# A change to a kernel

A Trainium2 kernel in Tile. Each change is traced through the code before it is run; then its result is given, and at the end why.

## The inputs

From the reference program:

~~~python
D_MODEL = 1024
BATCH = 1
SEQ = 512
DEPTH = 2
MEM_LEN = 256
HEAD_DIM = 64
N_SB_HEADS = 8
N_FOX_HEADS = 8
N_MEM_HEADS = 4
MEM_HEAD_DIM = 128
SB_W = N_SB_HEADS * HEAD_DIM
FOX_W = N_FOX_HEADS * HEAD_DIM
MEM_W = N_MEM_HEADS * MEM_HEAD_DIM
N_BRANCH = 3
IN_W = 3 * SB_W + 3 * FOX_W + N_FOX_HEADS + MEM_W
D_FF = ((8 * D_MODEL // 3 + 127) // 128) * 128
Q_BLOCK = 128
RMS_EPS = 1e-6
kernel_name = 'hybrid_sb_fox_mem_macaron'
_drawn_inputs = setup_inputs
def setup_inputs(seed: int = 0) -> dict:
    key = jax.random.key(seed)
    ks = jax.random.split(key, 32)
    L = DEPTH
    def w(k, shape, fan_in):
        return jax.random.normal(k, shape, jnp.float32) * (fan_in ** -0.5)
    def gain(k, shape):
        return 1.0 + 0.05 * jax.random.normal(k, shape, jnp.float32)
    return {
        'x': jax.random.normal(ks[0], (BATCH, SEQ, D_MODEL), jnp.float32),
        'mem': jax.random.normal(ks[1], (BATCH, MEM_LEN, D_MODEL), jnp.float32),
        'ffn1_pre_g': gain(ks[2], (L, D_MODEL)),
        'ffn1_post_g': gain(ks[3], (L, D_MODEL)),
        'ffn1_w_gate': w(ks[4], (L, D_MODEL, D_FF), D_MODEL),
        'ffn1_w_up': w(ks[5], (L, D_MODEL, D_FF), D_MODEL),
        'ffn1_w_down': w(ks[6], (L, D_FF, D_MODEL), D_FF),
        'mix_pre_g': gain(ks[7], (L, D_MODEL)),
        'mix_post_g': gain(ks[8], (L, D_MODEL)),
        'w_in': w(ks[9], (L, D_MODEL, IN_W), D_MODEL),
        'b_forget': 2.0 + 0.5 * jax.random.normal(ks[10], (L, N_FOX_HEADS), jnp.float32),
        'mem_norm_g': gain(ks[11], (D_MODEL,)),
        'w_mem_kv': w(ks[12], (L, D_MODEL, 2 * MEM_W), D_MODEL),
        'w_gate': w(ks[13], (L, D_MODEL, N_BRANCH * D_MODEL), D_MODEL),
        'b_gate': 0.02 * jax.random.normal(ks[14], (L, N_BRANCH * D_MODEL), jnp.float32),
        'w_br_sb': w(ks[15], (L, SB_W, D_MODEL), SB_W),
        'w_br_fox': w(ks[16], (L, FOX_W, D_MODEL), FOX_W),
        'w_br_mem': w(ks[17], (L, MEM_W, D_MODEL), MEM_W),
        'w_out': w(ks[18], (L, D_MODEL, D_MODEL), D_MODEL),
        'ffn2_pre_g': gain(ks[19], (L, D_MODEL)),
        'ffn2_post_g': gain(ks[20], (L, D_MODEL)),
        'ffn2_w_gate': w(ks[21], (L, D_MODEL, D_FF), D_MODEL),
        'ffn2_w_up': w(ks[22], (L, D_MODEL, D_FF), D_MODEL),
        'ffn2_w_down': w(ks[23], (L, D_FF, D_MODEL), D_FF),
    }
def setup_inputs(seed=0):
    import zlib
    import numpy as np
    out = dict(_drawn_inputs(seed))
    spreads = {}
    factors = {'mem_norm_g': 5.854, 'b_gate': 7.169}
    for name, (base, spread) in spreads.items():
        noise = np.random.default_rng([zlib.crc32(name.encode()), seed]).standard_normal(out[name].shape)
        drawn = base * np.exp(spread * noise) if base else spread * noise
        out[name] = __import__('jax').numpy.asarray(drawn.astype(out[name].dtype))
    for name, factor in factors.items():
        out[name] = (out[name] * factor).astype(out[name].dtype)
    return out
~~~

## The kernel

This version passes the check below. Parts that the changes do not touch are left out, as marked.

~~~python
import math
from contextlib import ExitStack
import concourse.bass as bass
import concourse.tile as tile
from concourse import mybir
from concourse.masks import make_identity
from concourse._compat import with_exitstack
F32 = mybir.dt.float32
F32R = mybir.dt.float32r
BF16 = mybir.dt.bfloat16
AF = mybir.ActivationFunctionType
ALU = mybir.AluOpType
AX = mybir.AxisListType
PSUM = bass.MemoryType.PSUM
P = 128
EPS = 1e-6
@with_exitstack
def kernel_body(
    ctx: ExitStack,
    tc: tile.TileContext,
    x: bass.AP,
    mem: bass.AP,
# ... lines 23 to 45 left out
):
    nc = tc.nc
    _, S, D = x.shape
    M = mem.shape[1]
    L = w_in.shape[0]
    NT = S // P
    ND = D // P
    MT = M // P
    HD = 64
    NP = 4
    NH = 8
    HEAD_ROWS = ((slice(0, HD), slice(HD, P), 0), (slice(HD, P), slice(0, HD), 1))
    NMH = 4
    FF_CHUNKS = (6, 8, 8)
    TRI = (0, 512, 896, 1152)
    TRIW = 1408
    QLO = (0, 128, 256, 256)
    cst = ctx.enter_context(tc.tile_pool(name="cst", bufs=1))
    sb = ctx.enter_context(tc.tile_pool(name="sb", bufs=1))
    ps = ctx.enter_context(tc.tile_pool(name="ps", bufs=1, space=PSUM))
    nc.scalar.preload_act_table_set("natural_log_exp_and_others")
    ident = cst.tile([P, P], F32, name="ident")
    make_identity(nc, ident)
    ident16 = cst.tile([P, P], BF16, name="ident16")
    mean_w = cst.tile([P, P], F32, name="mean_w")
    nc.vector.memset(mean_w[:], 1.0 / D)
    eps_t = cst.tile([P, 1], F32, name="eps_t")
    nc.vector.memset(eps_t[:], EPS)
    one_t = cst.tile([P, 1], F32, name="one_t")
    nc.vector.memset(one_t[:], 1.0)
    negones = cst.tile([P, P], F32R, name="negones")
    negtri = cst.tile([P, P], F32R, name="negtri")
    causal16 = cst.tile([P, P], BF16, name="causal16")
    strict16 = cst.tile([P, P], BF16, name="strict16")
    sel = cst.tile([104, NH], F32, name="sel")
    def tmp(name):
        return sb.tile([P, S], F32, tag="f32t", bufs=5, name=name)
    BUFS = {"u": 4, "v": 6, "q": 2, "k": 2, "o": 8, "tri": 2, "raw": 2, "rs": 1, "wh": 4, "wl": 4, "f": 4}
    def stile(shape, tag, name, dt=F32R):
        return sb.tile(shape, dt, tag=tag, bufs=BUFS[tag], name=name)
    def blk(tag, name):
        return stile([P, 2, S], tag, name)
    def pbank(tag, name):
        return ps.tile([P, S], F32, tag=tag, bufs=4, name=name)
    gain_srcs = (ffn1_pre_g, ffn1_post_g, mix_pre_g, mix_post_g, ffn2_pre_g, ffn2_post_g)
    LD = L * ND
    gains = cst.tile([P, 6, L, ND], F32, name="gains")
    memg = cst.tile([P, ND], F32, name="memg")
    nbgate = cst.tile([P, L, 3 * ND], F32, name="nbgate")
    bfor = cst.tile([104, L], F32, name="bfor")
    vec0 = cst.tile([LD, P], F32, name="vec0")
    nc.sync.dma_start(vec0[:], gain_srcs[0].rearrange("l (d p) -> (l d) p", p=P))
    def first_gain():
        pt = pbank("z", "vec0_t")
        nc.tensor.transpose(pt[:, 0:LD], vec0[:], ident[0:LD, 0:LD])
        nc.scalar.copy(gains[:, 0].rearrange("p l d -> p (l d)"), pt[:, 0:LD])
    def vectors():
        vecs, n = tmp("vecs"), 5 * LD + ND
        for i in range(1, 6):
            nc.gpsimd.dma_start(vecs[(i - 1) * LD:i * LD, 0:P], gain_srcs[i].rearrange("l (d p) -> (l d) p", p=P))
        nc.gpsimd.dma_start(vecs[5 * LD:n, 0:P], mem_norm_g.rearrange("(d p) -> d p", p=P))
        nc.gpsimd.dma_start(vecs[0:3 * LD, P:2 * P], b_gate.rearrange("l (d p) -> (l d) p", p=P))
        yield 0.0
        pt = pbank("z", "vecs_t")
        nc.tensor.transpose(pt[:, 0:n], vecs[0:n, 0:P], ident[0:n, 0:n])
        nc.tensor.transpose(pt[:, P:P + 3 * LD], vecs[0:3 * LD, P:2 * P], ident[0:3 * LD, 0:3 * LD])
        for i in range(1, 6):
            nc.scalar.mul(gains[:, i].rearrange("p l d -> p (l d)"), pt[:, (i - 1) * LD:i * LD],
                          0.5 if i in (1, 5) else 1.0)
        nc.scalar.copy(memg[:], pt[:, 5 * LD:n])
        nc.scalar.mul(nbgate[:].rearrange("p l d -> p (l d)"), pt[:, P:P + 3 * LD], -1.0)
        yield 0.2
    def more_constants():
        nc.vector.tensor_copy(ident16[:], ident[:])
        t0 = tmp("c0")
        nc.vector.memset(t0[:, :P], -1.0)
        nc.vector.tensor_copy(negones[:], t0[:, :P])
        nc.gpsimd.affine_select(out=t0[:, P:2 * P], in_=t0[:, :P], pattern=[[-1, P]], compare_op=ALU.is_ge,
                                fill=0.0, base=0, channel_multiplier=1)
        nc.vector.tensor_copy(negtri[:], t0[:, P:2 * P])
        nc.vector.memset(t0[:, 2 * P:3 * P], 0.0)
        nc.gpsimd.affine_select(out=t0[:, 3 * P:], in_=t0[:, 2 * P:3 * P], pattern=[[-1, P]], compare_op=ALU.is_ge,
                                fill=-1e30, base=0, channel_multiplier=1)
        nc.vector.tensor_copy(causal16[:], t0[:, 3 * P:])
        nc.gpsimd.affine_select(out=t0[:, 3 * P:], in_=t0[:, 2 * P:3 * P], pattern=[[1, P]], compare_op=ALU.is_gt,
                                fill=-1e30, base=0, channel_multiplier=-1)
        nc.vector.tensor_copy(strict16[:], t0[:, 3 * P:])
        t1 = tmp("c1")
        nc.vector.memset(t1[:104, :8], 0.0)
        for c in (0, 32, 64, 96):
            nc.vector.tensor_scalar(t1[c:c + 8, :8], ident[c:c + 8, c:c + 8], -1.0, None, ALU.mult)
        nc.vector.tensor_copy(sel[:], t1[:104, :8])
        nc.vector.memset(bfor[:], 0.0)
        with nc.allow_non_contiguous_dma(reason="small vectors"):
            for c in (0, 32, 64, 96):
                nc.gpsimd.dma_start(bfor[c:c + 8, :], b_forget.rearrange("l h -> h l"))
    HALVES = (slice(0, S // 2), slice(S // 2, S))
    FULL = slice(0, S)
    def halves_of(c):
        return [h for h in HALVES if c.start <= h.start < c.stop]
    def split(h_ap, l_ap, src, scale=None):
        if scale is None:
            nc.scalar.copy(h_ap, src)
            nc.vector.tensor_tensor(l_ap, src, h_ap.bitcast(F32), ALU.subtract)
        else:
            nc.scalar.activation(h_ap, src, AF.Copy, scale=scale)
            nc.vector.scalar_tensor_tensor(l_ap, src, scale, h_ap.bitcast(F32), ALU.mult, ALU.subtract)
    def log1p_exp(t, z, bias=0.0):
        nc.scalar.activation(t, z, AF.Exp, bias=bias)
        nc.vector.tensor_scalar(t, t, 2.0 ** 62, None, ALU.min)
        nc.scalar.activation(t, t, AF.Ln, bias=one_t[:t.shape[0]])
    def sigmoid_neg(t, z, bias):
        log1p_exp(t, z, bias=bias)
        nc.vector.scalar_tensor_tensor(t, z, bias, t, ALU.add, ALU.max)
        nc.scalar.activation(t, t, AF.Exp, scale=-1.0)
    def mm3(pt, lh, ll, rh, rl, start, stop, free=False):
        nc.tensor.matmul(pt, lh, rh, start=start, stop=False, skip_group_check=free)
        nc.tensor.matmul(pt, lh, rl, start=False, stop=False, skip_group_check=free)
        nc.tensor.matmul(pt, ll, rh, start=False, stop=stop, skip_group_check=free)
    def gemm(pt, units, m, act, ks=None):
        last = sum(un.nk for un in units) - 1
        for un in units:
            for k in range(un.nk):
                kk = un.k0 + k
                if ks is not None and kk not in ks:
                    continue
                c = slice(m * P, (m + 1) * P)
                ah, al = act(kk)
                mm3(pt, un.h[:, k, c], un.l[:, k, c], ah, al, kk == 0, kk == last)
                yield 3 * pt.shape[1] * PE_US
    def pair_act(ts):
        return lambda k, c=FULL: (ts[k // 2][:, k % 2, 0, c], ts[k // 2][:, k % 2, 1, c])
    def list_act(ts):
        return lambda k, c=FULL: (ts[k][:, 0, c], ts[k][:, 1, c])
    PE_US = 1 / 2370.0
    class Unit:
        def __init__(self, src, k0, nk, c0, ncol, name, scale=None):
            self.tags = ("wh", "wl")
            self.src, self.k0, self.nk, self.c0, self.ncol, self.name, self.scale = src, k0, nk, c0, ncol, name, scale
            self.h = None
        def load(self):
            if self.h is not None:
                return
            shape = [P, self.nk, self.ncol]
            raw = stile(shape, "raw", "raw_" + self.name, F32)
# ... lines 191 to 198 left out
            split(self.h, self.l, raw[:], scale=self.scale)
    def wpair(src, ktiles, c0, name, scale=None):
        return [Unit(src, k, min(4, ktiles - k), c0, 256, f"{name}_{k}", scale) for k in range(0, ktiles, 4)]
    class Queue:
        AHEAD = 4
        def __init__(self):
            self.jobs, self.at, self.gen, self.hold = [], 0, None, False
        def add(self, units, run):
            self.jobs.append((units, run))
            return len(self.jobs)
        def step(self, limit):
            while True:
                if self.gen is None:
                    if self.at >= limit:
                        return None
                    for un in self.jobs[self.at][0]:
                        un.load()
                    if not self.hold:
                        self.load_ahead()
                    self.gen = self.jobs[self.at][1]()
# ... lines 219 to 222 left out
        def load_ahead(self, n=AHEAD):
            ahead, i = 0, self.at + 1
            while i < len(self.jobs) and ahead < n:
                for un in self.jobs[i][0]:
                    un.load()
                    ahead += 1
                i += 1
            self.hold = False
        def until(self, n):
            while self.step(n) is not None:
                pass
        def weave(self, chain, limit, later=None):
            t = 0.0
            for kind, us_ in chain:
# ... lines 237 to 239 left out
                if kind == "open":
                    limit = later
                    continue
                if kind == "load":
                    self.load_ahead(us_)
                    continue
                ready = t + us_
                while t < ready:
                    dt = self.step(limit)
                    t = ready if dt is None else t + dt
    Q = Queue()
    def newton_rstd(r, nt, ms):
        nc.scalar.activation(r, ms, AF.Ln, bias=eps_t[:])
        nc.scalar.activation(r, r, AF.Exp, scale=-0.5)
        nc.vector.scalar_tensor_tensor(nt, ms, EPS, r, ALU.add, ALU.mult)
        nc.vector.scalar_tensor_tensor(nt, nt, -0.5, r, ALU.mult, ALU.mult)
        nc.vector.scalar_tensor_tensor(r, nt, 1.5, r, ALU.add, ALU.mult)
    class Norm:
        def __init__(self, name, tag=None):
            self.name, self.last = name, {}
            self.acc = stile([P, S], tag, "acc_" + name, F32) if tag else tmp("acc_" + name)
        def square(self, d, src, c):
            if d == 0:
                nc.scalar.square(self.acc[:, c], src)
                return
            sq = tmp(f"sq_{self.name}_{d}_{c.start}")
            nc.scalar.square(sq[:, c], src)
            self.accumulate(d, sq[:, c], c)
        def square2(self, i, src, c):
            n = c.stop - c.start
            sq = tmp(f"sq_{self.name}_{i}_{c.start}")
            s2 = sq[:, :2 * n].rearrange("p (e q) -> p e q", e=2)
            nc.scalar.square(s2, src)
            if i == 0:
                nc.gpsimd.tensor_tensor(self.acc[:, c], s2[:, 0], s2[:, 1], ALU.add)
            else:
                for e in range(2):
                    self.accumulate(2 * i + e, s2[:, e], c)
        def accumulate(self, d, sq, c):
            if d == ND - 1:
                self.last[c.start] = sq
            else:
                nc.gpsimd.tensor_tensor(self.acc[:, c], self.acc[:, c], sq, ALU.add)
        def rstd(self, c):
            pt = pbank("z", f"ms_{self.name}_{c.start}")
            nc.tensor.matmul(pt[:, c], mean_w[:], self.acc[:, c], start=True, stop=False)
            nc.tensor.matmul(pt[:, c], mean_w[:], self.last[c.start], start=False, stop=True)
            r = self.acc[:, c]
            newton_rstd(r, tmp(f"nt_{self.name}_{c.start}")[:, c], pt[:, c])
            return r.unsqueeze(1).broadcast_to([P, 2, c.stop - c.start])
    hT = []
    hsave = nc.dram_tensor("hsave", (ND // 2, P, 2, S), F32, kind="Internal").ap()
    def new_h(name):
        hT[:] = [stile([P, 2, S], "o", f"h{name}_{i}", F32) for i in range(ND // 2)]
    def new_f(name):
        return [stile([P, 2, S], "f", f"{name}_{i}", F32) for i in range(ND // 2)]
    class Sub:
        def __init__(self, name, g_post, g_pre, deferred=False):
            self.name, self.g_post, self.g_pre, self.deferred = name, g_post, g_pre, deferred
            self.us, self.turned = [], {}
        def begin(self):
            self.fs, self.nrm = new_f("f" + self.name), Norm("f" + self.name)
        def gained(self, d, c):
            f = self.fs[d // 2][:, d % 2]
            for h in halves_of(c):
                self.nrm.square(d, f[:, h], h)
            nc.scalar.activation(f[:, c], f[:, c], AF.Copy, scale=self.g_post[:, d:d + 1])
        def alloc(self):
            if not self.us:
                self.nxt = Norm("h" + self.name, "rs" if self.deferred else None)
                self.us = [stile([P, 2, 2, S], "u", f"us_{self.name}_{i}") for i in range(ND // 2)]
        def pre_h(self, i, c):
            for e in range(2):
                nc.scalar.activation(self.us[i][:, e, 0, c], hT[i][:, e, c], AF.Copy,
                                     scale=self.g_pre[:, 2 * i + e:2 * i + e + 1])
        def pre_l(self, i, c):
            for e in range(2):
                nc.vector.scalar_tensor_tensor(self.us[i][:, e, 1, c], hT[i][:, e, c],
                                               self.g_pre[:, 2 * i + e:2 * i + e + 1],
                                               self.us[i][:, e, 0, c].bitcast(F32), ALU.mult, ALU.subtract)
        def residual(self, c):
            r = self.nrm.rstd(c)
            yield ("pe", 0.9)
            yield ("wait", W_R0)
            if not self.deferred and c == HALVES[1]:
                self.nxt.rstd(HALVES[0])
                yield ("pe", 0.9)
            for i in range(ND // 2):
                f, h = self.fs[i][:, :, c], hT[i][:, :, c]
                nc.vector.tensor_tensor(f, f, r, ALU.mult)
                nc.vector.tensor_tensor(h, h, f, ALU.add)
                if self.deferred:
                    self.pre_h(i, c)
                    if i > 0:
                        self.pre_l(i - 1, c)
                        self.nxt.square2(i - 1, hT[i - 1][:, :, c], c)
                else:
                    self.nxt.square2(i, h, c)
                    for e in range(2):
                        nc.scalar.activation(f[:, e], h[:, e], AF.Copy, scale=self.g_pre[:, 2 * i + e:2 * i + e + 1])
                yield ("wait", W_PAIR)
            if self.deferred:
                i = ND // 2 - 1
                self.pre_l(i, c)
                self.nxt.square2(i, hT[i][:, :, c], c)
        def normed(self, c):
            r = self.nxt.acc[:, c].unsqueeze(1).broadcast_to([P, 2, c.stop - c.start])
            for i in range(ND // 2):
                f = self.fs[i][:, :, c]
                nc.vector.tensor_tensor(f, f, r, ALU.mult)
                split(self.us[i][:, :, 0, c], self.us[i][:, :, 1, c], f)
                yield ("wait", W_NPAIR)
        def token_h(self):
            self.hs = [stile([P, D], "v", f"hs{t}", F32) for t in range(NT)]
            for t in range(NT):
                for hf in range(2):
                    self.turn(hT, t, hf)
                    (nc.scalar.copy if hf else nc.vector.tensor_copy)(self.hs[t][:, hf * S:(hf + 1) * S], self.turned.pop((t, hf))[:])
                    yield 0.45
        def turn(self, src, t, hf):
            pt = self.turned[t, hf] = pbank("z", f"tt{t}_{hf}")
            for e in range(4):
                nc.tensor.transpose(pt[:, e * P:(e + 1) * P], src[2 * hf + e // 2][:, e % 2, t * P:(t + 1) * P], ident[:])
        def finish(self, c):
            tiles = range(c.start // P, c.stop // P)
            yield ("wait", W_RSTD)
            if c == HALVES[0]:
                for t in tiles:
                    self.turn(self.fs, t, 0)
            n = len(tiles)
            pt = pbank("z", f"ms_out{c.start}")
            for i, t in enumerate(tiles):
                for k, sq in enumerate((self.nrm.acc[:, c], self.nrm.last[c.start])):
                    nc.tensor.matmul(pt[:, i:i + 1], sq[:, i * P:(i + 1) * P], mean_w[:, 0:1],
                                     start=(i == 0 and k == 0), stop=(i == n - 1 and k == 1))
            st = sb.tile([P, 2 * n], F32, tag="st4", bufs=4, name=f"rst{c.start}")
            r, nt = st[:, :n], st[:, n:]
            newton_rstd(r, nt, pt[:, :n])
            for hf in range(2):
                for t in tiles:
                    if (t, hf) not in self.turned:
                        self.turn(self.fs, t, hf)
            yield ("pe", 1.5)
            for hf in range(2):
                for i, t in enumerate(tiles):
                    o = self.hs[t][:, hf * S:(hf + 1) * S]
                    nc.vector.scalar_tensor_tensor(o, self.turned.pop((t, hf))[:], r[:, i:i + 1], o, ALU.mult, ALU.add)
                    nc.sync.dma_start(out[0, t * P:(t + 1) * P, hf * S:(hf + 1) * S], o)
            if c == HALVES[0]:
                yield ("wait", 5.0)
                for t in range(c.stop // P, NT):
                    self.turn(self.fs, t, 0)
                yield ("pe", 0.9)
        def factors(self):
            yield ("wait", W_DF0)
            self.nxt.rstd(HALVES[0])
            yield ("pe", 0.9)
            yield ("wait", W_DF1)
            self.nxt.rstd(HALVES[1])
            yield ("pe", 0.9)
        def chain(self, c):
            self.alloc()
            Q.hold = True
            yield ("wait", W_RSTD)
            yield from self.residual(c)
            if c == HALVES[0]:
                yield ("load", 4)
            elif self.deferred:
                yield ("open", 0)
                yield from self.factors()
                yield ("load", 2)
            else:
                yield from self.normed(HALVES[0])
                yield ("load", 4)
                yield ("wait", W_RES)
                self.nxt.rstd(HALVES[1])
                yield ("pe", 0.9)
                yield ("wait", W_N0)
                yield from self.normed(HALVES[1])
    W_DF0, W_DF1 = 0.0, 4.0
    W_R0, W_PAIR, W_N0, W_NPAIR = 4.0, 1.6, 1.5, 1.3
    W_RSTD, W_RES = 2.0, 2.0
    def ffn(l, src, wg, wu, wd, dst, name, spare, aside=None):
        hid, st = {}, {}
        tags = ["q"] * 2 + ["k"] * 2 + ["o"] * 4 + ["v"] * 2
        act = lambda k, c=FULL: pair_act(src.us)(k, c)
        def hidden(f, pg, pu):
            s, r = tmp(f"s{name}_{f}"), src.nxt.acc
            nc.vector.tensor_tensor(s[:], pg[:], r[:], ALU.mult)
            nc.scalar.activation(s[:], s[:], AF.Silu)
            nc.vector.tensor_tensor(s[:], pu[:], s[:], ALU.mult)
            nc.gpsimd.tensor_tensor(s[:], s[:], r[:], ALU.mult)
            hid[f] = blk(tags[f % len(tags)], f"hid{name}_{f}")
            split(hid[f][:, 0], hid[f][:, 1], s[:])
            if f == sum(FF_CHUNKS) - 1:
                tc.keep_in_program_order(nc.scalar.preload_act_table_set("natural_log_exp_and_others"))
        def halved(f, ug, uu, half):
            if half == 0:
                st["p"] = [pbank("mm", f"p{x}{name}_{f + m}") for x in "gu" for m in range(2)]
            c = HALVES[half]
            for i, pt in enumerate(st["p"]):
                yield from gemm(pt[:, c], (ug, uu)[i // 2], i % 2, lambda k: act(k, c))
            if half == 1:
                for m in range(2):
                    hidden(f + m, st["p"][m], st["p"][2 + m])
        def gates(f, ug):
            st[f] = [pbank("mm", f"pg{name}_{f + m}") for m in range(2)]
            for m in range(2):
                yield from gemm(st[f][m][:], ug, m, act)
        def ups(f, uu):
            for m in range(2):
                pu = pbank("mm", f"pu{name}_{f + m}")
                yield from gemm(pu[:], uu, m, act)
                hidden(f + m, st[f][m], pu)
        def down_out(ci, d, pt, c):
            if ci == 0 and d == 0:
                dst.begin()
            f = dst.fs[d // 2][:, d % 2, c]
            if ci == 0:
                nc.scalar.copy(f, pt[:, c])
            else:
                nc.vector.tensor_tensor(f, f, pt[:, c], ALU.add)
            if ci == len(FF_CHUNKS) - 1:
                dst.gained(d, c)
        f0, marks = 0, {}
        for ci, nch in enumerate(FF_CHUNKS):
            for f in range(f0, f0 + nch, 2):
                ug = wpair(wg[l], ND, f * P, f"g{name}_{f}")
                uu = wpair(wu[l], ND, f * P, f"u{name}_{f}")
                if f == 0:
                    marks["early"] = ug + uu
                    for un, place in zip(ug + uu, ("tri", "tri", (spare, spare), (spare, spare))):
                        un.tags = place
                    marks["first_a"] = Q.add(ug + uu, lambda ug=ug, uu=uu: halved(0, ug, uu, 0))
# ... lines 474 to 486 left out
    def down(w, ktiles, act, emit, name, marks=None, slow_k=None):
        st = {}
        def group(dp, un):
            for m in range(2):
                d = 2 * dp + m
                pt = pbank("mm", f"p{name}_{d}")
                yield from gemm(pt[:], un, m, act)
                emit(d, pt, FULL)
        def late(uns, half):
            if half == 0:
                st["p"] = [pbank("mm", f"p{name}_{ND // 2 + i}") for i in range(4)]
            c = HALVES[half]
            for i, pt in enumerate(st["p"]):
                yield from gemm(pt[:, c], uns[i // 2], i % 2, lambda k: act(k, c))
                emit(ND // 2 + i, pt, c)
        def slow(uns):
            pts = [pbank("mm", f"p{name}_{i}") for i in range(4)]
            for ks in (range(slow_k), range(slow_k, ktiles)):
                for i, pt in enumerate(pts):
                    yield from gemm(pt[:], uns[i // 2], i % 2, act, ks)
                    if ks.stop == ktiles:
                        emit(i, pt, FULL)
# ... lines 509 to 516 left out
    mem_rstd = cst.tile([P, MT, 2], F32, name="mem_rstd")
    def mem_norm(l, mn):
        mn[:] = [stile([P, ND, M], "tri", f"mn{l}_{i}") for i in range(2)]
# ... lines 520 to 552 left out
        def keys(c, un):
            kt = stile([P, 2, 2, M], "v", f"mk{l}_{c}")
            for m in range(2):
                pt = pbank("mm", f"pmk{l}_{c}_{m}")
                yield from gemm(pt[:, :M], un, m, mact)
                split(kt[:, 0, m], kt[:, 1, m], pt[:, :M])
            ks.append(kt)
        def values(c, un):
            vt = stile([P, 2, MT, 256], "v", f"mv{l}_{c}")
            pt = yield from vproj(un, mact, range(MT), f"pmv{l}_{c}")
            split(vt[:, 0].rearrange("p t c -> p (t c)"), vt[:, 1].rearrange("p t c -> p (t c)"), pt[:])
            vs.append(vt)
# ... lines 565 to 572 left out
        pt = pbank("mm", name)
# ... lines 574 to 585 left out
    def tri_tile(name):
        t = stile([P, 2, TRIW], "tri", name)
        nc.gpsimd.memset(t[:, :, TRI[3]:TRI[3] + P].bitcast(F32), 0.0)
        return t
    def attend(pv, j, vts, pj, tri, ot, name):
        r, rl, _ = HEAD_ROWS[j]
        for kt in range(NT):
            lo = QLO[kt]
            v = vts[kt // 2][:, 2 * (kt % 2) + pj, 2 * j:2 * j + 2, :].rearrange("p e c -> p (e c)")
            for part in range(2):
                nc.tensor.matmul(pv[:, lo:], v, tri[:, part, TRI[kt]:TRI[kt] + S - lo], start=(kt == 0 and part == 0),
                                 stop=(kt == NT - 1 and part == 1), skip_group_check=True)
        s = tmp("s" + name)
        nc.scalar.copy(s[r], pv[rl])
        nc.vector.tensor_tensor(s[r], pv[r], s[r], ALU.add)
        split(ot[r, 0], ot[r, 1], s[r])
    def stick_head(q, k, vts, pj, j, ot, name):
        r = HEAD_ROWS[j][0]
        sp = tri_tile("sp" + name)
        rs = stile([P, 2, 640], "rs", "rs" + name)
# ... lines 606 to 625 left out
        yield ("pe", 1.5)
        yield ("wait", W_SB0)
        wt = tri_tile("w" + name)
        for kt in order:
# ... lines 630 to 645 left out
        yield ("pe", 2.0)
        yield ("wait", W_SB1)
        attend(pbank("mm", "pv" + name), j, vts, pj, wt, ot, name)
        yield ("pe", 1.2)
    def fox_pre(q, k, j, hd, cs, name):
        r, ro, _ = HEAD_ROWS[j]
        rs_ = slice(ro.start, min(ro.stop, 104))
        qk = stile([P, 2, 640], "rs", "qk" + name)
        nc.gpsimd.tensor_copy(qk[r, 0, :S], q[r, j])
        nc.gpsimd.tensor_copy(qk[r, 1, :S], k[r, 2])
        nc.gpsimd.memset(qk[ro, 0, :S].bitcast(F32), 1.0)
        nc.vector.tensor_scalar(qk[rs_, 1, :S], cs[rs_].bitcast(F32), sel[rs_, hd:hd + 1], None, ALU.mult)
        return qk
    def fox_head(q, k, vts, pj, j, qk, ot, name, ahead):
        rc = slice(0, 104 if j == 0 else P)
        ptile = []
        for i in range(NT):
# ... lines 663 to 669 left out
            st = sb.tile([P, 2], F32, tag="st", bufs=8, name=f"st{name}_{i}")
# ... lines 671 to 676 left out
        yield ("pe", 1.5)
        yield ("wait", W_FX0)
        tri = tri_tile("pt" + name)
        for kt in range(NT):
# ... lines 681 to 686 left out
        yield ("pe", 1.1)
        yield ("wait", W_FX1)
        ahead()
        attend(pbank("mm", "pv" + name), j, vts, pj, tri, ot, name)
        yield ("pe", 1.2)
    def mem_head(q, ks, vs, hd, ot, name):
        scale = P ** -0.5
        pts = []
        for i2 in range(NT // 2):
            pz = pbank("z", f"z{name}_{i2}")
            for e in range(2):
                i = 2 * i2 + e
                qs = slice(i * P, (i + 1) * P)
                kk = ks[hd // 2]
                mm3(pz[:, e * M:(e + 1) * M], q[:, 0, qs], q[:, 1, qs],
                    kk[:, 0, hd % 2], kk[:, 1, hd % 2], e == 0, e == 1)
            st = sb.tile([P, 4], F32, tag="st4", bufs=4, name=f"st{name}_{i2}")
            p = tmp(f"p{name}_{i2}")
            nc.vector.tensor_reduce(st[:, 0:2], pz[:].rearrange("p (e m) -> p e m", e=2), AX.X, ALU.max, negate=True)
            nc.vector.tensor_scalar(st[:, 0:2], st[:, 0:2], scale, None, ALU.mult)
            for e in range(2):
                c = slice(e * M, (e + 1) * M)
                nc.scalar.activation(p[:, c], pz[:, c], AF.Exp, bias=st[:, e:e + 1], scale=scale,
                                     accum_out=st[:, 2 + e:3 + e])
            nc.vector.reciprocal(st[:, 2:4], st[:, 2:4])
            for e in range(2):
                c = slice(e * M, (e + 1) * M)
                nc.vector.tensor_scalar(p[:, c], p[:, c], st[:, 2 + e:3 + e], None, ALU.mult)
            pts.append(p)
        yield ("pe", 1.3)
        yield ("wait", W_MM0)
        tri = stile([P, 2, TRIW], "tri", "pt" + name)
        for kt in range(MT):
            pt = pbank("z", f"pt{name}_{kt}")
            for i in range(NT):
                a = (i % 2) * M + kt * P
                nc.tensor.transpose(pt[:, i * P:(i + 1) * P], pts[i // 2][:, a:a + P], ident[:])
            c = slice(kt * S, (kt + 1) * S)
            split(tri[:, 0, c], tri[:, 1, c], pt[:])
        yield ("pe", 0.9)
        yield ("wait", W_MM1)
        pv = pbank("mm", "pv" + name)
        for kt in range(MT):
            c = slice(kt * S, (kt + 1) * S)
            vc = slice((hd % 2) * P, (hd % 2 + 1) * P)
            v = vs[hd // 2]
            mm3(pv[:], v[:, 0, kt, vc], v[:, 1, kt, vc], tri[:, 0, c], tri[:, 1, c], kt == 0, kt == MT - 1)
        split(ot[:, 0], ot[:, 1], pv[:])
        yield ("pe", 1.3)
    W_SB0, W_SB1 = 7.0, 7.0
    W_FX0, W_FX1 = 6.0, 5.0
    W_MM0, W_MM1 = 4.0, 3.5
    def forget_cumsum(l, act, holder):
        raw = sb.tile([P, ND, NH], F32, tag="wfr", bufs=1, name=f"wfr{l}")
        with nc.allow_non_contiguous_dma(reason="eight columns"):
            nc.sync.dma_start(raw[:], w_in[l, :, 3072:3080].rearrange("(k p) c -> p k c", p=P))
        wf = [stile([P, ND, 104], "v", f"wf{l}_{i}") for i in range(2)]
        for i in range(2):
            nc.gpsimd.memset(wf[i][:].bitcast(F32), 0.0)
        for c in (0, 32, 64, 96):
            split(wf[0][:, :, c:c + 8], wf[1][:, :, c:c + 8], raw[:])
        pt = pbank("mm", f"pfl{l}")
        for k in range(ND):
            mm3(pt[:104], wf[0][:, k], wf[1][:, k], *act(k), k == 0, k == ND - 1)
            yield 3 * S * PE_US
        a, b = tmp(f"fa{l}"), tmp(f"fb{l}")
        nc.vector.tensor_scalar(b[:104], pt[:104], bfor[:, l:l + 1], -1.0, ALU.add, ALU.mult)
        log1p_exp(a[:104], b[:104])
        nc.vector.tensor_tensor(a[:104], b[:104], a[:104], ALU.max)
        nc.vector.tensor_tensor_scan(b[:104], one_t[:104].broadcast_to([104, S]), a[:104], 0.0, ALU.mult, ALU.subtract)
        cs = sb.tile([104, S], F32R, tag="cs", bufs=1, name=f"cs{l}")
        nc.vector.tensor_copy(cs[:], b[:104])
        for c in (32, 96):
            nc.vector.tensor_tensor(cs[c:c + 8], b[c:c + 8], cs[c:c + 8].bitcast(F32), ALU.subtract)
        holder["cs"] = cs
    def mixing(l, src, ks, vs, dst):
        act = lambda k, c=FULL: pair_act(src.us)(k, c)
        st, marks = {}, {}
        def q_mem(uns, half):
            if half == 0:
                st["p"] = [pbank("mm", f"pqm{l}_{i}") for i in range(NMH)]
            c = HALVES[half]
            for i, pt in enumerate(st["p"]):
                yield from gemm(pt[:, c], uns[i // 2], i % 2, lambda k: act(k, c))
            if half == 1:
                st["qm"] = [blk("qk"[i % 2], f"qm{l}_{i}") for i in range(NMH)]
                for i in range(NMH):
                    split(st["qm"][i][:, 0], st["qm"][i][:, 1], st["p"][i][:])
        def v_half(br, c, un):
            for i in range(NT // 2):
                vt = stile([P, 4, 4, HD], "v", f"v{l}_{br}_{c}_{i}")
                st.setdefault(("v", br, c), []).append(vt)
                pt = yield from vproj(un, act, (2 * i, 2 * i + 1), f"pv{l}_{br}_{c}_{i}")
                split(vt[:, :, 0:4:3, :], vt[:, :, 1:3, :], pt[:].rearrange("p (a e c) -> p a e c", a=4, e=2))
        def proj(key, un, scale):
            nm = f"{key[0]}{l}_{key[1]}_{key[2]}"
            pt = pbank("mm", "p" + nm)
# ... lines 784 to 793 left out
        def project(br, p):
            base = br * 1536
            if p % 2 == 0:
                un = wpair(w_in[l], ND, base + 1024 + p * P, f"v{l}_{br}_{p}")
                Q.add(un, lambda: v_half(br, p // 2, un))
            for x, off, scale in (("q", 0, 0.125), ("k", 512, None)):
                un1 = Unit(w_in[l], 0, ND, base + off + p * P, P, f"{x}{l}_{br}_{p}")
                marks[br, p] = Q.add([un1], lambda x=x, un1=un1, scale=scale: proj((x, br, p), un1, scale))
# ... lines 802 to 840 left out
        def out_emit(d, pt, c):
            if d == 0:
                dst.begin()
                new_h(f"m{l}")
                for i in range(ND // 2):
                    nc.sync.dma_start(hT[i][:], hsave[i])
            nc.scalar.copy(dst.fs[d // 2][:, d % 2, c], pt[:, c])
            dst.gained(d, c)
        down(w_out[l], ND, lambda k, c=FULL: list_act(st["ms"])(k, c), out_emit, f"wo{l}", marks, slow_k=6)
        def run():
# ... lines 851 to 854 left out
            def mems():
                gens = [mem_head(st["qm"][i], ks, vs, i, st["o", 2][i], f"m{l}_{i}") for i in range(NMH)]
                def part(g):
                    for kind, us_ in g:
                        yield (kind, us_)
                        if kind == "wait":
                            return
                yield from part(gens[0])
                for i in range(NMH):
                    if i + 1 < NMH:
                        yield from ((k_, u_) for k_, u_ in part(gens[i + 1]) if k_ == "pe")
                    yield from gens[i]
            Q.weave(mems(), marks[0, 0])
            fx = {}
            for br in range(2):
                st["o", br] = [blk("o", f"o{l}_{br}_{p}") for p in range(NP)]
                for p in range(NP):
# ... lines 872 to 874 left out
                    for j in range(2):
                        nm = f"{'sf'[br]}{l}_{p}_{j}"
                        ot = st["o", br][p]
                        if br == 0:
                            head = stick_head(q, k, vt, p % 2, j, ot, nm)
                        else:
                            def pre(p, j):
                                if j == 2:
                                    p, j = p + 1, 0
                                if p < NP and (p, j) not in fx and ("k", br, p) in st:
                                    fx[p, j] = fox_pre(st["q", br, p], st["k", br, p], j, 2 * p + j, st["cs"], f"{l}_{p}_{j}")
                            pre(p, j)
                            head = fox_head(q, k, vt, p % 2, j, fx[p, j], ot, nm, lambda p=p, j=j: pre(p, j + 1))
                        Q.weave(head, marks["m", br, p])
                Q.until(marks["m", br, NP - 1])
        marks["run"] = run
        return marks
    LAYERS = range(L)
    kvs = [([], []) for _ in LAYERS]
    subs = [Sub("x", None, gains[:, 0, 0], True)]
    for l in LAYERS:
        subs.append(Sub(f"a{l}", gains[:, 1, l], gains[:, 2, l]))
        subs.append(Sub(f"b{l}", gains[:, 3, l], gains[:, 4, l], True))
        subs.append(Sub(f"c{l}", gains[:, 5, l], gains[:, 0, l + 1] if l < L - 1 else None, l < L - 1))
    def start(sub, half):
        c = HALVES[half]
        for t in range(2 * half, 2 * half + 2):
            ts_ = slice(t * P, (t + 1) * P)
            for hf in range(2):
                pt = pbank("z", f"xt{t}_{hf}")
                for e in range(4):
                    d = 4 * hf + e
                    nc.tensor.transpose(pt[:, e * P:(e + 1) * P], xraw[t][:, d * P:(d + 1) * P], ident[:])
                for i in range(2):
                    nc.vector.tensor_copy(hT[2 * hf + i][:, :, ts_],
                                          pt[:, i * 256:(i + 1) * 256].rearrange("p (e q) -> p e q", e=2))
            yield ("pe", 0.9)
        if half == 0:
            first_gain()
        for i in range(ND // 2):
            sub.pre_h(i, c)
            sub.pre_l(i, c)
        for i in range(ND // 2):
            sub.nxt.square2(i, hT[i][:, :, c], c)
        if half == 1:
            yield ("open", 0)
            yield from sub.factors()
    def boundary(sub, before, after, later=None, early=()):
        Q.until(before["late_a"] - 1)
        for un in early:
            un.load()
        Q.until(before["late_a"])
        Q.weave(sub.chain(HALVES[0]), before["late_b"])
        Q.until(before["late_b"])
        Q.weave(sub.chain(HALVES[1]), after, later)
    new_h("x")
    subs[0].alloc()
    xraw = [stile([P, D], "v", f"xraw{t}", F32) for t in range(NT)]
    mc = None
    for l in LAYERS:
        i, mn = 3 * l, []
        ma = ffn(l, subs[i], ffn1_w_gate, ffn1_w_up, ffn1_w_down, subs[i + 1], f"a{l}", "v",
# ... lines 937 to 939 left out
        if l == 0:
            for half, limit in enumerate((0, ma["first_a"])):
                for t in range(2 * half, 2 * half + 2):
                    nc.sync.dma_start(xraw[t][:], x[0, t * P:(t + 1) * P, :])
                for un in Q.jobs[0][0][2 * half:2 * half + 2]:
                    un.load()
                Q.weave(start(subs[0], half), limit, ma["first_b"])
            more_constants()
        else:
            boundary(subs[i], mc, ma["first_a"], ma["first_b"], ma["early"])
        boundary(subs[i + 1], ma, kv_end)
        mb["run"]()
        mc = ffn(l, subs[i + 2], ffn2_w_gate, ffn2_w_up, ffn2_w_down, subs[i + 3], f"c{l}", "o",
                 subs[i + 3].token_h if l == L - 1 else None)
        boundary(subs[i + 2], mb, mc["first_a"], mc["first_b"], mc["early"])
    Q.until(mc["late_a"])
    Q.weave(subs[-1].finish(HALVES[0]), mc["late_b"])
    Q.until(mc["late_b"])
    for step in subs[-1].finish(HALVES[1]):
        pass
_INS = ['x', 'mem', 'ffn1_pre_g', 'ffn1_post_g', 'ffn1_w_gate', 'ffn1_w_up', 'ffn1_w_down',
# ... lines 961 to 963 left out
def kernel(**inputs):
# ... lines 965 to 969 left out
    for name in _INS:
        a = _np.ascontiguousarray(inputs[name])
        arrays[f"in_{name}_dram"] = a
        args.append(nc.dram_tensor(f"in_{name}_dram", a.shape, mybir.dt.from_np(a.dtype), kind="ExternalInput").ap())
    args.append(nc.dram_tensor("out_0_dram", (1, 512, 1024), F32, kind="ExternalOutput").ap())
# ... lines 975 to 979 left out
~~~

## The check

Each version is built for the chip and then run in the instruction-level simulator with its race detector on. The run must end, and the outputs must be finite and agree with the reference within bounds. A version can fail by a data race, a semaphore race, a deadlock, NaN or inf, wrong values, a read of memory that it has not written, or a refusal by the build. The simulator fills memory that was never written with NaN and refuses most reads of bytes that still belong to an earlier tile. Tile gives a tile its slot at its first write; tiles of one tag take their slots in the order in which the code first writes them, while other ready work may be reordered; a deadlock over slots is found when the kernel is built. The race detector takes semaphore waits and drains, with what follows from them, as order. Queue order serves between TensorE's matmuls and transposes, except in the row-tile case below; on another engine it does not order a compute instruction's write after an earlier compute instruction's read, whatever the distance. It also counts as data races, when nothing orders them, two engines on one PSUM bank and 32-partition quadrant, reads included; two matmuls from different row tiles of one tiling mode into one bank and quadrant; and two Pool instructions in which different Q7 cores both read or both write the same 16 partitions, the cores being counted from each operand's start partition. A wait on an engine's compute instruction covers its earlier compute instructions. Most reads of SBUF or PSUM bytes last written under another tensor's name are refused, padding included.

## Change 1, to the kernel above

~~~diff
--- before.py
+++ after.py
@@ -69,6 +69,8 @@
     ident16 = cst.tile([P, P], BF16, name="ident16")
     mean_w = cst.tile([P, P], F32, name="mean_w")
     nc.vector.memset(mean_w[:], 1.0 / D)
+    mean_r = cst.tile([P, P], F32R, name="mean_r")
+    nc.vector.tensor_copy(mean_r[:], mean_w[:])
     eps_t = cst.tile([P, 1], F32, name="eps_t")
     nc.vector.memset(eps_t[:], EPS)
     one_t = cst.tile([P, 1], F32, name="one_t")
@@ -80,7 +82,7 @@
     sel = cst.tile([104, NH], F32, name="sel")
     def tmp(name):
         return sb.tile([P, S], F32, tag="f32t", bufs=5, name=name)
-    BUFS = {"u": 4, "v": 6, "q": 2, "k": 2, "o": 8, "tri": 2, "raw": 2, "rs": 1, "wh": 4, "wl": 4, "f": 4}
+    BUFS = {"u": 4, "v": 6, "q": 2, "k": 2, "o": 8, "tri": 2, "raw": 2, "rs": 1, "cs": 1, "wh": 4, "wl": 4, "f": 4}
     def stile(shape, tag, name, dt=F32R):
         return sb.tile(shape, dt, tag=tag, bufs=BUFS[tag], name=name)
     def blk(tag, name):
@@ -93,11 +95,11 @@
     memg = cst.tile([P, ND], F32, name="memg")
     nbgate = cst.tile([P, L, 3 * ND], F32, name="nbgate")
     bfor = cst.tile([104, L], F32, name="bfor")
-    vec0 = cst.tile([LD, P], F32, name="vec0")
-    nc.sync.dma_start(vec0[:], gain_srcs[0].rearrange("l (d p) -> (l d) p", p=P))
+    vec0 = tmp("vec0")[:LD, :P]
+    nc.sync.dma_start(vec0, gain_srcs[0].rearrange("l (d p) -> (l d) p", p=P))
     def first_gain():
         pt = pbank("z", "vec0_t")
-        nc.tensor.transpose(pt[:, 0:LD], vec0[:], ident[0:LD, 0:LD])
+        nc.tensor.transpose(pt[:, 0:LD], vec0, ident[0:LD, 0:LD])
         nc.scalar.copy(gains[:, 0].rearrange("p l d -> p (l d)"), pt[:, 0:LD])
     def vectors():
         vecs, n = tmp("vecs"), 5 * LD + ND
@@ -255,9 +257,13 @@
         nc.vector.scalar_tensor_tensor(nt, nt, -0.5, r, ALU.mult, ALU.mult)
         nc.vector.scalar_tensor_tensor(r, nt, 1.5, r, ALU.add, ALU.mult)
     class Norm:
-        def __init__(self, name, tag=None):
-            self.name, self.last = name, {}
-            self.acc = stile([P, S], tag, "acc_" + name, F32) if tag else tmp("acc_" + name)
+        def __init__(self, name, urgent=True):
+            self.name, self.urgent, self.last = name, urgent, {}
+            if urgent:
+                self.acc = tmp("acc_" + name)[:]
+            else:
+                both = stile([P, 2, 640], "rs", "acc_" + name)
+                self.acc, self.spare = both[:, 0, :S].bitcast(F32), both[:, 1, :S]
         def square(self, d, src, c):
             if d == 0:
                 nc.scalar.square(self.acc[:, c], src)
@@ -276,14 +282,20 @@
                 for e in range(2):
                     self.accumulate(2 * i + e, s2[:, e], c)
         def accumulate(self, d, sq, c):
-            if d == ND - 1:
+            if self.urgent and d == ND - 1:
                 self.last[c.start] = sq
             else:
                 nc.gpsimd.tensor_tensor(self.acc[:, c], self.acc[:, c], sq, ALU.add)
         def rstd(self, c):
             pt = pbank("z", f"ms_{self.name}_{c.start}")
-            nc.tensor.matmul(pt[:, c], mean_w[:], self.acc[:, c], start=True, stop=False)
-            nc.tensor.matmul(pt[:, c], mean_w[:], self.last[c.start], start=False, stop=True)
+            if self.urgent:
+                nc.tensor.matmul(pt[:, c], mean_w[:], self.acc[:, c], start=True, stop=False)
+                nc.tensor.matmul(pt[:, c], mean_w[:], self.last[c.start], start=False, stop=True)
+            else:
+                p = self.spare.rearrange("p (e q) -> p e q", e=2)
+                split(p[:, 0], p[:, 1], self.acc[:, c])
+                nc.tensor.matmul(pt[:, c], mean_r[:], p[:, 0], start=True, stop=False)
+                nc.tensor.matmul(pt[:, c], mean_r[:], p[:, 1], start=False, stop=True)
             r = self.acc[:, c]
             newton_rstd(r, tmp(f"nt_{self.name}_{c.start}")[:, c], pt[:, c])
             return r.unsqueeze(1).broadcast_to([P, 2, c.stop - c.start])
@@ -306,7 +318,7 @@
             nc.scalar.activation(f[:, c], f[:, c], AF.Copy, scale=self.g_post[:, d:d + 1])
         def alloc(self):
             if not self.us:
-                self.nxt = Norm("h" + self.name, "rs" if self.deferred else None)
+                self.nxt = Norm("h" + self.name, not self.deferred)
                 self.us = [stile([P, 2, 2, S], "u", f"us_{self.name}_{i}") for i in range(ND // 2)]
         def pre_h(self, i, c):
             for e in range(2):
@@ -390,8 +402,8 @@
                 for t in range(c.stop // P, NT):
                     self.turn(self.fs, t, 0)
                 yield ("pe", 0.9)
-        def factors(self):
-            yield ("wait", W_DF0)
+        def factors(self, first=0.0):
+            yield ("wait", W_DF0 + first)
             self.nxt.rstd(HALVES[0])
             yield ("pe", 0.9)
             yield ("wait", W_DF1)
@@ -416,7 +428,7 @@
                 yield ("pe", 0.9)
                 yield ("wait", W_N0)
                 yield from self.normed(HALVES[1])
-    W_DF0, W_DF1 = 0.0, 4.0
+    W_DF0, W_DF1 = 1.0, 5.0
     W_R0, W_PAIR, W_N0, W_NPAIR = 4.0, 1.6, 1.5, 1.3
     W_RSTD, W_RES = 2.0, 2.0
     def ffn(l, src, wg, wu, wd, dst, name, spare, aside=None):
@@ -425,10 +437,10 @@
         act = lambda k, c=FULL: pair_act(src.us)(k, c)
         def hidden(f, pg, pu):
             s, r = tmp(f"s{name}_{f}"), src.nxt.acc
-            nc.vector.tensor_tensor(s[:], pg[:], r[:], ALU.mult)
+            nc.vector.tensor_tensor(s[:], pg[:], r, ALU.mult)
             nc.scalar.activation(s[:], s[:], AF.Silu)
             nc.vector.tensor_tensor(s[:], pu[:], s[:], ALU.mult)
-            nc.gpsimd.tensor_tensor(s[:], s[:], r[:], ALU.mult)
+            nc.gpsimd.tensor_tensor(s[:], s[:], r, ALU.mult)
             hid[f] = blk(tags[f % len(tags)], f"hid{name}_{f}")
             split(hid[f][:, 0], hid[f][:, 1], s[:])
             if f == sum(FF_CHUNKS) - 1:
@@ -733,7 +745,7 @@
             mm3(pv[:], v[:, 0, kt, vc], v[:, 1, kt, vc], tri[:, 0, c], tri[:, 1, c], kt == 0, kt == MT - 1)
         split(ot[:, 0], ot[:, 1], pv[:])
         yield ("pe", 1.3)
-    W_SB0, W_SB1 = 7.0, 7.0
+    W_SB0, W_SB1 = 8.0, 6.0
     W_FX0, W_FX1 = 6.0, 5.0
     W_MM0, W_MM1 = 4.0, 3.5
     def forget_cumsum(l, act, holder):
@@ -896,29 +908,36 @@
         subs.append(Sub(f"a{l}", gains[:, 1, l], gains[:, 2, l]))
         subs.append(Sub(f"b{l}", gains[:, 3, l], gains[:, 4, l], True))
         subs.append(Sub(f"c{l}", gains[:, 5, l], gains[:, 0, l + 1] if l < L - 1 else None, l < L - 1))
+    W_ST = 6.0
     def start(sub, half):
-        c = HALVES[half]
+        c, pts = HALVES[half], {}
         for t in range(2 * half, 2 * half + 2):
-            ts_ = slice(t * P, (t + 1) * P)
             for hf in range(2):
-                pt = pbank("z", f"xt{t}_{hf}")
+                pt = pts[t, hf] = pbank("z", f"xt{t}_{hf}")
                 for e in range(4):
                     d = 4 * hf + e
                     nc.tensor.transpose(pt[:, e * P:(e + 1) * P], xraw[t][:, d * P:(d + 1) * P], ident[:])
-                for i in range(2):
-                    nc.vector.tensor_copy(hT[2 * hf + i][:, :, ts_],
-                                          pt[:, i * 256:(i + 1) * 256].rearrange("p (e q) -> p e q", e=2))
             yield ("pe", 0.9)
         if half == 0:
             first_gain()
-        for i in range(ND // 2):
-            sub.pre_h(i, c)
-            sub.pre_l(i, c)
+        for hf in range(2):
+            for t in range(2 * half, 2 * half + 2):
+                ts_, pt = slice(t * P, (t + 1) * P), pts[t, hf]
+                for e in range(4):
+                    d = 4 * hf + e
+                    u, src, g = sub.us[d // 2][:, d % 2, :, ts_], pt[:, e * P:(e + 1) * P], sub.g_pre[:, d:d + 1]
+                    nc.scalar.activation(u[:, 0], src, AF.Copy, scale=g)
+                    nc.vector.scalar_tensor_tensor(u[:, 1], src, g, u[:, 0].bitcast(F32), ALU.mult, ALU.subtract)
+        for t in range(2 * half, 2 * half + 2):
+            ts_ = slice(t * P, (t + 1) * P)
+            for i in range(ND // 2):
+                nc.vector.tensor_copy(hT[i][:, :, ts_],
+                                      pts[t, i // 2][:, (i % 2) * 256:(i % 2 + 1) * 256].rearrange("p (e q) -> p e q", e=2))
         for i in range(ND // 2):
             sub.nxt.square2(i, hT[i][:, :, c], c)
         if half == 1:
             yield ("open", 0)
-            yield from sub.factors()
+            yield from sub.factors(W_ST)
     def boundary(sub, before, after, later=None, early=()):
         Q.until(before["late_a"] - 1)
         for un in early:
~~~

### Trace

1. The diff, hunk by hunk.
 - `mean_r`: new F32R constant in `cst`, [128,128], written by VectorE from `mean_w`; 512 bytes per partition.
 - `BUFS` gains `"cs": 1`.
 - `vec0` moves from `cst` to a `tmp` tile (tag `f32t`, 5 slots), sliced to [16,128].
 - `Norm.__init__`: `urgent` replaces `tag`. The deferred case takes an F32R tile [P,2,640] on tag `rs` (1 slot), with `acc` and `spare` as slices of it.
 - `accumulate` and `rstd`: the deferred case sums every square into `acc`, splits it into `spare`, and multiplies by `mean_r`.
 - `alloc`: passes `not self.deferred`.
 - `factors` takes `first`; the waits `W_DF0`, `W_DF1`, `W_SB0`, `W_SB1` change, and `W_ST` is new.
 - `hidden`: `r[:]` becomes `r`.
 - `start`: the PSUM tiles `pts[t, hf]` (tag `z`) are all transposed first. Then comes `first_gain`, then the `us` writes taken straight from PSUM with `g_pre`, then the `hT` copies.

2. `mean_r`. `nc.vector.memset(mean_w[:], 1.0 / D)` precedes `nc.vector.tensor_copy(mean_r[:], mean_w[:])`, and Tile orders the pair by its tracked read-after-write. The value 1/1024 is a power of two, so rounding to F32R cannot change it. Space: 512 bytes are added in `cst`. The removed `vec0` was [16,128] F32, also 512 bytes per partition, so that pool's total does not move. The `rs` slot already held [P,2,640], or 5120 bytes, for `stick_head` and `fox_pre`, and slots are sized to the largest tile of the tag. Nothing grows.

3. `"cs": 1` in `BUFS`. `forget_cumsum` still calls `sb.tile([104, S], F32R, tag="cs", bufs=1, ...)` directly. The entry is unused in the printed lines and changes nothing there.

4. `vec0` as a `tmp` tile. The DMA writes `vec0` rows 0..15, columns 0..127. `first_gain` transposes exactly those with `ident[0:LD, 0:LD]`, LD = 2*8 = 16. No padding is read. Does it hold an `f32t` slot that something ahead of it needs? It takes one slot of five. In half 0 nothing printed in `start` ahead of `first_gain` asks for `f32t`, because `square2` comes after it. This tag closes by itself.

5. The deferred `Norm`. For i = 0, `square2` writes `self.acc[:, c]` by a GpSimd add of `s2[:, 0]` and `s2[:, 1]`. For i = 1..3 it calls `accumulate` with d = 2..7; at d = 7 `urgent` is False, so that square is added too and `last` is never needed. Both halves of `acc` are therefore written before `rstd` reads them. GpSimd touches only SBUF here.

6. The deferred `rstd`. `spare` is [P,512], viewed as (2,256). `split(p[:, 0], p[:, 1], self.acc[:, c])` writes the high part with ScalarE and the remainder with VectorE, each 256 wide, as is `pt[:, c]`. Both matmul operands are F32R and were written as F32R. The second half overwrites `spare` after the first half's matmuls; Tile tracks that write-after-read. The two matmuls form one start/stop group in one bank. The sum of high part and remainder carries the mean closely. No fault here.

7. `rs` with one slot. The previous holder was also on `rs` when deferred, with the same lifetime: `acc` is read by `hidden`. Sharing with `rs` and `qk` tiles of the heads is unchanged in order. In `hidden`, `r` is now an AP, matching the AP that `acc` has become; the urgent `acc` carries `[:]`, so `finish`, which slices `self.nrm.acc[:, c]`, still gets an AP.

8. The wait constants. They feed `yield ("wait", ...)` only, which decides how much queue work is woven in. `weave` and `step` are partly left out, but the printed part shows only a time budget.

9. `start`, half 0, by hand. `pbank("z", ...)` allocates with `bufs=4`; each tile is [128,512] F32, 2 KiB, one bank.
 - t = 0, hf = 0: `xt0_0`, four transposes, z slot 1.
 - t = 0, hf = 1: `xt0_1`, z slot 2. Yield.
 - t = 1, hf = 0: `xt1_0`, z slot 3.
 - t = 1, hf = 1: `xt1_1`, z slot 4. Yield.
 Before the change each tile was drained by two `tensor_copy` instructions straight after its transposes, so slots came free one after another. Those copies now sit after the `us` writes. No reader of any of the four tiles has been written so far.

10. Next: `if half == 0: first_gain()`. It does `pt = pbank("z", "vec0_t")` and `nc.tensor.transpose(pt[:, 0:LD], vec0, ...)`. This is the fifth `z` tile, first written after the other four. Which slot can it take? One of the four must be released, and a release depends on all accessors of the tile.

11. The accessors of `xt0_0` still to come are `nc.scalar.activation(u[:, 0], src, AF.Copy, scale=g)`, the `scalar_tensor_tensor` with the same `src` and `g`, and the `hT` copies. Here `g = sub.g_pre[:, d:d + 1]`. For `subs[0]`, `g_pre` is `gains[:, 0, 0]`.

12. Who writes `gains[:, 0]`? Only `nc.scalar.copy(gains[:, 0]..., pt[:, 0:LD])` in `first_gain`, reading `vec0_t`; `vectors` writes indices 1 to 5. The activation is later in the code, so it carries a read-after-write on that copy.

13. Can another of the four come free without `gains`? All four (t, hf) pairs run through the same hf/t/e loops, each with four activations taking `g`. `xt0_1`, `xt1_0` and `xt1_1` use columns of the same `gains[:, 0, 0]`. None is released first.

14. Can reordering help? `vec0_t` cannot be written before the four, because tiles of one tag are first written in code order. Moving the `hT` copies earlier would not help, since the activations still hold each tile. The `mm` banks are another tag. The cycle is: `vec0_t` transpose → slot of an `xt` tile → its activations → `gains[:, 0]` → copy from `vec0_t`.

15. Half 1, briefly: four more `xt` tiles, no `first_gain`, and the gains would already exist; its slots would turn over in order. The us values would match the former ones, since PSUM and `hT` hold the same x. ScalarE and VectorE reads of one bank are serialized by Tile.

16. Weighing. The new `rstd`, the `f32t` home of `vec0` and the `rs` tile all close. The slot cycle in half 0 of `start` does not depend on timing or on the left-out lines: four unreleased `z` tiles, a fifth demanded, and every release waiting on the fifth. It is met when the build schedules the kernel. The forecast is a deadlock over slots of tag `z` found at build.

Verdict before the run: it deadlocks (chance of passing: 3 in 100).

### Result

The version deadlocked.

~~~text
DeadlockException: Deadlock detected!
Tile vec0_t_136 (needed by I-137, InstMatmult from kernel.py::102) is waiting for a slot of tag 'z' of pool 'ps' (bufs=4); all of that tag's slots are held by xt0_0_116, xt0_1_121, xt1_0_126, xt1_1_131.
Tile wfr1_14088 (needed by I-14089, InstDMACopy from kernel.py::754) is waiting for a slot of tag 'wfr' of pool 'sb' (bufs=1); all of that tag's slots are held by wfr0_3585.
Tile raw_ua0_4_0_630 (needed by I-631, InstDMACopy from kernel.py::193) is waiting for a slot of tag 'raw' of pool 'sb' (bufs=2); all of that tag's slots are held by raw_ga0_4_0_568, raw_ga0_4_4_574.
Tile wh_ga0_4_0_570 (needed by I-572, InstTensorCopy from kernel.py::150) is waiting for a slot of tag 'wh' of pool 'sb' (bufs=4); all of that tag's slots are held by wh_ga0_2_0_285, wh_ga0_2_4_291, wh_ua0_2_0_297, wh_ua0_2_4_303.
If the tiles on a line above must be live at the same time, raise bufs= for their tag or give some of them another tag.
  line 994, in kernel: with tile.TileContext(nc) as tc:
~~~

## Trying a fix

Steps 9 to 14 found it: `vec0_t_136`, wanted by I-137, is the fifth `z` tile, while `xt0_0_116`, `xt0_1_121`, `xt1_0_126` and `xt1_1_131` hold all four slots and need its gains. A repair must call `first_gain` before those four transposes.

~~~diff
--- before.py
+++ after.py
@@ -912,4 +912,6 @@
     def start(sub, half):
         c, pts = HALVES[half], {}
+        if half == 0:
+            first_gain()
         for t in range(2 * half, 2 * half + 2):
             for hf in range(2):
@@ -919,6 +921,4 @@
                     nc.tensor.transpose(pt[:, e * P:(e + 1) * P], xraw[t][:, d * P:(d + 1) * P], ident[:])
             yield ("pe", 0.9)
-        if half == 0:
-            first_gain()
         for hf in range(2):
             for t in range(2 * half, 2 * half + 2):
~~~

`vec0_t` becomes the first `z` tile and needs only `vec0` and `ident`. Its copy to `gains[:, 0]` releases it, so `xt1_1` can take that slot; the `us` writes then have their gains, and the `hT` copies after them free the rest for half 1. No space is added. The remaining risk is a second fault behind the deadlock, chiefly in the new `rs` slices or in `hidden` reading `acc` before the later `rstd`; the printed waits place both `rstd` calls first. Chance of passing: 88 in 100.

The patched version was refused by the build.

~~~text
DOES NOT COMPILE: [INTERNAL_ERROR] [NCC_INLA001] Unhandled exception with message: === BIR verification failed ===
Reason: Instruction output is consumed by FP32r matmult I-380 but is not rounded to FP32r
Instruction: I-181
Opcode: TensorTensor
Instruction Source: (TensorTensor: I-181)Source Kernel "kernel:"File "kernel.py",line 280
Output index: 0
Argument AP:
Access Pattern: [[1280,128],[1,256]]
Offset: 0
Memory Location: {acc_hx_95}@SB<0,63616>(128x5120)#Internal DebugInfo: <acc_hx_95||[128, 2, 640]>
[cut]
~~~

### A second try, on top of the first

The first fault is gone: the slots of `z` were allocated. It had hidden a refusal. I-181, the GpSimd add in `square2`, writes 256 F32 elements at offset 0 of `acc_hx_95`, [128, 2, 640]. Its name and shape are those of `both`, of which `acc` is a bitcast slice. FP32r matmul I-380 consumes that location. In `rstd` the FP32r operand there is `spare`, which starts at element 640, so the verifier evidently judges the whole allocation; `accumulate` and `newton_rstd` write plain F32 there too. The line that set it off is `both = stile(...)`. A repair needs an F32 tile for `acc` and a separate F32R tile for `spare`. Tag `cs` suits `spare`: its slot already has 2048 bytes per partition, and the printed calls put each deferred `rstd` outside the use of `cs{l}`.

~~~diff
--- before.py
+++ after.py
@@ -263,6 +263,6 @@
                 self.acc = tmp("acc_" + name)[:]
             else:
-                both = stile([P, 2, 640], "rs", "acc_" + name)
-                self.acc, self.spare = both[:, 0, :S].bitcast(F32), both[:, 1, :S]
+                self.acc = stile([P, S], "rs", "acc_" + name, F32)[:]
+                self.spare = stile([P, S], "cs", "spare_" + name)[:]
         def square(self, d, src, c):
             if d == 0:
~~~

Every printed write to the new `spare` tile comes from `split` with F32R output, and `acc` is never a matmul operand in the deferred case. The `rs` and `cs` slots keep their sizes, so no space is added. The risk is the single `cs` slot: first writes run `hx`, `cs0`, `hb0`, `hc0`, `cs1`, `hb1`, each likely after the last use of the one before. A left-out late read of `cs`, or another unrounded operand, could still fail. Chance of passing: 88 in 100.

The patched version passed the check.

The build and simulated run pass, not a chip run; the patch cures both faults. It gives up `spare` inside `rs`, and `first_gain` now precedes the x transposes. "must call `first_gain` before those four transposes" is false: before the transposes of the fourth tile suffices. "A repair needs an F32 tile for `acc` and a separate F32R tile for `spare`" is too strong: multiplying a plain F32 `acc` by `mean_w`, as before the change, also leaves no FP32r matmul on it, but gives up the F32R product. "the printed calls put each deferred `rstd` outside the use of `cs{l}`" guessed: `forget_cumsum`'s call is left out, as are lines of `weave` behind "the printed waits".

## Why change 1 failed

Tile decides the first fault: a slot is held until its tile's last accessor, and tiles of one tag are first written in code order. Before the change the `hT` copies drained each `xt` tile, so no release depended on a gain.

The build's verifier decides the second. It refuses an FP32r matmul whose operand's allocation has an output not rounded to FP32r, even where, as here, the printed slices do not overlap. Not every write through an F32 view is refused: the memset `nc.gpsimd.memset(wf[i][:].bitcast(F32), 0.0)` fills an F32R tile that `mm3` reads, and that kernel passes. Before the change the deferred `acc` was a plain F32 tile, multiplied by the F32 `mean_w`, so no FP32r matmul consumed its allocation.

On a chip. The build stops while the instructions are being ordered, so no program exists and nothing reaches a chip.

The trace in hindsight. Steps 9, 12 and 14 decided the first fault and hold: step 9 counted four `z` tiles with no reader yet, step 12 found the sole writer of `gains[:, 0]`, and step 14 closed the cycle. Step 8 leaned on `weave` and `step`, partly left out, without harm. The trace missed the second fault. Step 6 noted rightly that the slices given to the matmuls were written as F32R, but its "No fault here" was wrong: step 5 had already named the plain F32 adds into `acc`, which shared the tile with `spare`. Step 16's claim that the new `rstd` and the `rs` tile close fell with it. The patched version passed with the two in separate tiles.

To carry over. When a change moves the reads that drain a set of PSUM tiles later, count the tiles of that tag live at each later request, and check whether any remaining reader needs a value that comes, directly or through other instructions, from a tile still waiting for a slot of that tag. When it packs an F32R matmul operand into one tile with plain F32 data, check every write to that tile, not only those to the slice that the matmul reads.
